# Weight-ring and combination storage in the gated retention products, Seven/Eight order, and the order of the two latent projections

A Trainium2 kernel in Tile, reviewed for correctness before it was run.

## The reference

~~~python
import math
import jax, jax.numpy as jnp
from jax import lax
import numpy as np
D_MODEL = 2048
BATCH = 1
SEQ = 256
DEPTH = 1
CHUNK = 64
Q_BLOCK = 128
EPS = 1e-6
ROPE_THETA = 10000.0
RET_HEADS = 8
RET_QK_DIM = 128
RET_V_DIM = 256
RET_QK_W = RET_HEADS * RET_QK_DIM
RET_V_W = RET_HEADS * RET_V_DIM
MLA_HEADS = 16
Q_LORA = 512
KV_LORA = 512
QK_NOPE = 128
QK_ROPE = 64
V_HEAD = 128
MLA_QK_DIM = QK_NOPE + QK_ROPE
MLA_V_W = MLA_HEADS * V_HEAD
D_FF = 4 * D_MODEL
IN_SPLITS = (RET_QK_W, RET_QK_W, RET_V_W, RET_V_W, Q_LORA, KV_LORA, QK_ROPE, D_MODEL, D_MODEL)
N_IN = sum(IN_SPLITS)
kernel_name = "hybrid_retention_mla_gated_encoder"
def _rmsnorm(x, g):
    x32 = x.astype(jnp.float32)
    y = x32 * lax.rsqrt(jnp.mean(x32 * x32, axis=-1, keepdims=True) + EPS)
    return (y * g.astype(jnp.float32)).astype(x.dtype)
def _rope(t, positions):
    half = t.shape[-1] // 2
    inv = ROPE_THETA ** (-jnp.arange(half, dtype=jnp.float32) / half)
    ang = positions.astype(jnp.float32)[..., None] * inv
    cos = jnp.cos(ang)[:, :, None, :]
    sin = jnp.sin(ang)[:, :, None, :]
    t32 = t.astype(jnp.float32)
    t1, t2 = t32[..., :half], t32[..., half:]
    out = jnp.concatenate([t1 * cos - t2 * sin, t2 * cos + t1 * sin], axis=-1)
    return out.astype(t.dtype)
def _retention(q, k, v):
    B, S, H, dk = q.shape
    dv = v.shape[-1]
    nc = S // CHUNK
    log_gamma = jnp.log(1.0 - 2.0 ** (-5.0 - jnp.arange(H, dtype=jnp.float32)))
    def to_chunks(t):
        return t.reshape(B, nc, CHUNK, H, t.shape[-1]).transpose(1, 0, 3, 2, 4)
    pos = jnp.arange(CHUNK, dtype=jnp.float32)
    lg = log_gamma[:, None]
    intra = jnp.exp(lg[..., None] * jnp.abs(pos[:, None] - pos[None, :]))
    q_dec = jnp.exp(lg * (pos + 1.0))
    k_dec = jnp.exp(lg * (CHUNK - 1.0 - pos))
    c_dec = jnp.exp(log_gamma * CHUNK)
    def step(state, inp):
        qi, ki, vi = inp
        s = jnp.einsum('bhnd,bhmd->bhnm', qi, ki) * intra
        o = (jnp.einsum('bhnm,bhme->bhne', s, vi)
             + jnp.einsum('bhnd,bhde->bhne', qi * q_dec[..., None], state))
        state = state * c_dec[:, None, None] + jnp.einsum(
            'bhmd,bhme->bhde', ki * k_dec[..., None], vi)
        return state, o
    state0 = jnp.zeros((B, H, dk, dv), jnp.float32)
    _, o = lax.scan(step, state0, (to_chunks(q), to_chunks(k), to_chunks(v)))
    return o.transpose(1, 0, 3, 2, 4).reshape(B, S, H, dv)
def _block_causal_attention(q, k, v, scale):
    B, S, H, dqk = q.shape
    nb = S // Q_BLOCK
    qb = q.reshape(B, nb, Q_BLOCK, H, dqk).transpose(1, 0, 2, 3, 4)
    key_chunk = jnp.arange(S) // CHUNK
    def one(args):
        qi, bi = args
        q_chunk = (bi * Q_BLOCK + jnp.arange(Q_BLOCK)) // CHUNK
        mask = key_chunk[None, :] <= q_chunk[:, None]
        s = jnp.einsum('bqhd,bkhd->bhqk', qi, k,
                       preferred_element_type=jnp.float32) * scale
        s = jnp.where(mask, s, -jnp.inf)
        p = jax.nn.softmax(s, axis=-1).astype(v.dtype)
        return jnp.einsum('bhqk,bkhe->bqhe', p, v)
    o = lax.map(one, (qb, jnp.arange(nb)))
    return o.transpose(1, 0, 2, 3, 4).reshape(B, S, H, v.shape[-1])
def _mixer(u, positions, w_in, ret_norm_g, w_ret_o, q_a_norm_g, w_q_b,
           kv_a_norm_g, w_kv_b, w_mla_o, w_out):
    B, S, _ = u.shape
    proj = u @ w_in
    offs = []
    acc = 0
    for w in IN_SPLITS[:-1]:
        acc += w
        offs.append(acc)
    (r_q, r_k, r_v, r_g, c_q, c_kv, k_pe, g_ret, g_mla) = jnp.split(proj, offs, axis=-1)
    rq = _rope(r_q.reshape(B, S, RET_HEADS, RET_QK_DIM), positions).astype(jnp.float32)
    rk = _rope(r_k.reshape(B, S, RET_HEADS, RET_QK_DIM), positions).astype(jnp.float32)
    rk = rk * (RET_QK_DIM ** -0.5)
    rv = r_v.reshape(B, S, RET_HEADS, RET_V_DIM).astype(jnp.float32)
    ry = _retention(rq, rk, rv)
    mu = jnp.mean(ry, axis=-1, keepdims=True)
    var = jnp.mean(jnp.square(ry - mu), axis=-1, keepdims=True)
    ry = ((ry - mu) * lax.rsqrt(var + EPS)).reshape(B, S, RET_V_W) * ret_norm_g.astype(jnp.float32)
    ry = ry.astype(u.dtype) * jax.nn.silu(r_g)
    y_ret = ry @ w_ret_o
    q = (_rmsnorm(c_q, q_a_norm_g) @ w_q_b).reshape(B, S, MLA_HEADS, MLA_QK_DIM)
    q_nope, q_pe = q[..., :QK_NOPE], _rope(q[..., QK_NOPE:], positions)
    kv = (_rmsnorm(c_kv, kv_a_norm_g) @ w_kv_b).reshape(B, S, MLA_HEADS, QK_NOPE + V_HEAD)
    k_nope, v = kv[..., :QK_NOPE], kv[..., QK_NOPE:]
    k_pe = _rope(k_pe.reshape(B, S, 1, QK_ROPE), positions)
    qf = jnp.concatenate([q_nope, q_pe], axis=-1)
    kf = jnp.concatenate([k_nope, jnp.broadcast_to(k_pe, (B, S, MLA_HEADS, QK_ROPE))], axis=-1)
    my = _block_causal_attention(qf, kf, v, MLA_QK_DIM ** -0.5)
    y_mla = my.reshape(B, S, MLA_V_W) @ w_mla_o
    merged = jax.nn.sigmoid(g_ret) * y_ret + jax.nn.sigmoid(g_mla) * y_mla
    return merged @ w_out
def setup_inputs(seed: int = 0) -> dict:
    key = jax.random.key(seed)
    ks = jax.random.split(key, 20)
    f32 = jnp.float32
    def nrm(k, shape, fan_in):
        return jax.random.normal(k, shape, f32) * (fan_in ** -0.5)
    def gain(k, shape):
        return 1.0 + 0.02 * jax.random.normal(k, shape, f32)
    x = jax.random.normal(ks[0], (BATCH, SEQ, D_MODEL), f32)
    start = jax.random.randint(ks[1], (BATCH, 1), 0, 4096, dtype=jnp.int32)
    positions = (start + jnp.arange(SEQ, dtype=jnp.int32)[None, :]).astype(jnp.int32)
    return {
        "x": x,
        "positions": positions,
        "norm_mix_g": gain(ks[2], (DEPTH, D_MODEL)),
        "w_in": nrm(ks[3], (DEPTH, D_MODEL, N_IN), D_MODEL),
        "ret_norm_g": gain(ks[4], (DEPTH, RET_V_W)),
        "w_ret_o": nrm(ks[5], (DEPTH, RET_V_W, D_MODEL), RET_V_W),
        "q_a_norm_g": gain(ks[6], (DEPTH, Q_LORA)),
        "w_q_b": nrm(ks[7], (DEPTH, Q_LORA, MLA_HEADS * MLA_QK_DIM), Q_LORA),
        "kv_a_norm_g": gain(ks[8], (DEPTH, KV_LORA)),
        "w_kv_b": nrm(ks[9], (DEPTH, KV_LORA, MLA_HEADS * (QK_NOPE + V_HEAD)), KV_LORA),
        "w_mla_o": nrm(ks[10], (DEPTH, MLA_V_W, D_MODEL), MLA_V_W),
        "w_out": nrm(ks[11], (DEPTH, D_MODEL, D_MODEL), D_MODEL),
        "norm_mlp_g": gain(ks[12], (DEPTH, D_MODEL)),
        "w_up": nrm(ks[13], (DEPTH, D_MODEL, D_FF), D_MODEL),
        "w_down": nrm(ks[14], (DEPTH, D_FF, D_MODEL), D_FF),
        "norm_f_g": gain(ks[15], (D_MODEL,)),
    }
def reference(x, positions, norm_mix_g, w_in, ret_norm_g, w_ret_o, q_a_norm_g, w_q_b,
              kv_a_norm_g, w_kv_b, w_mla_o, w_out, norm_mlp_g, w_up, w_down, norm_f_g):
    h = x
    for l in range(DEPTH):
        u = _rmsnorm(h, norm_mix_g[l])
        h = h + _mixer(u, positions, w_in[l], ret_norm_g[l], w_ret_o[l], q_a_norm_g[l],
                       w_q_b[l], kv_a_norm_g[l], w_kv_b[l], w_mla_o[l], w_out[l])
        z = _rmsnorm(h, norm_mlp_g[l]) @ w_up[l]
        h = h + jnp.square(jax.nn.relu(z)) @ w_down[l]
    return _rmsnorm(h, norm_f_g)
_drawn_inputs = setup_inputs
def setup_inputs(seed=0):
    import zlib
    import numpy as np
    out = dict(_drawn_inputs(seed))
    spreads = {}
    factors = {'norm_mix_g': 3.887,
     'ret_norm_g': 22.912,
     'q_a_norm_g': 24.533,
     'kv_a_norm_g': 26.908,
     'norm_mlp_g': 12.366,
     'norm_f_g': 20.905}
    for name, (base, spread) in spreads.items():
        noise = np.random.default_rng([zlib.crc32(name.encode()), seed]).standard_normal(out[name].shape)
        drawn = base * np.exp(spread * noise) if base else spread * noise
        out[name] = __import__('jax').numpy.asarray(drawn.astype(out[name].dtype))
    for name, factor in factors.items():
        out[name] = (out[name] * factor).astype(out[name].dtype)
    return out
~~~

## The kernel before

This version passed the check below.

Parts that the change does not touch are left out, as marked.

~~~python
import math
from contextlib import ExitStack
import numpy as np
import concourse.bass as bass
import concourse.bacc as bacc
import concourse.tile as tile
from concourse import mybir
from concourse._compat import with_exitstack
from concourse.bass_utils import run_bass_kernel_spmd
F32 = mybir.dt.float32
F32R = mybir.dt.float32r
BF16 = mybir.dt.bfloat16
I32 = mybir.dt.int32
AF = mybir.ActivationFunctionType
ALU = mybir.AluOpType
P = 128
S = 256
D = 2048
KT = D // P
LORA = 512
LT = LORA // P
RH = 8
MH = 16
CHUNK = 64
DFF = 8192
FT = DFF // P
SU = 3
SJ = KT // 2
ST = SU * 1024 // P
EARLY, LATE = 3, 2
AHEAD = 4
PAIRED = 6
MAKE = 7, 2 * EARLY + 18
SUMS = (4, 7, 10), (0, 1, 2)
MANUAL = {getattr(mybir.EngineType, n) for n in ('Activation', 'DVE', 'PE', 'SP', 'Pool')}
SSF = 68
DP = FT // 2
KP = KT // 2
FIRST, NEXT = (2, 4, 5), (1, 3, 5)
DS = (4, 7, 9, 12, 14, 17, 19, 22, 24, 27), (3, 5, 7, 9, 11, 13, 15, 17, 19, 21, 24, 27)
KEPT = 3
MORE = 3
EPS = 1e-6
QK_SCALE = float(192.0 ** -0.5)
LOWEST = -3.4e38
WARM = 8
MASKED = -3.0e38
MAGIC = 12582912.0
INV_2PI = float(np.float32(1.0 / (2.0 * math.pi)))
C1 = 6.25
C2 = 17.0 / 512.0
C3 = float(np.float32(2.0 * math.pi - C1 - C2))
PI_F = 3.1415925
V_MIX, V_RET, V_QA, V_KV, V_MLP, V_INV = 0, 16, 32, 36, 40, 56
N_VEC = 60
LEAD = S + 3 * P
LEAD_TILES = (0, 6, 12)
LEAD_CHUNKS = (0, 1, 2, 4, 6, 8, 10, 12, 14, 16)
C_ID, C_MASK = 0, 128
N_CONST = 512
# ... lines 61 to 68 left out
def _rope_cols():
# ... lines 70 to 73 left out
    c[:, 0] = np.tile(inv64, 2)
    c[:, 1] = np.tile(inv32, 4)
# ... lines 76 to 90 left out
def block_kernel(ctx: ExitStack, tc: tile.TileContext, A):
    nc = tc.nc
    V, SC, G, PE = nc.vector, nc.scalar, nc.gpsimd, nc.tensor
    act = ctx.enter_context(tc.tile_pool(name="act", bufs=6))
    wp = ctx.enter_context(tc.tile_pool(name="wp", bufs=3))
    cp = ctx.enter_context(tc.tile_pool(name="cp", bufs=1))
    pmm = ctx.enter_context(tc.tile_pool(name="pmm", bufs=4, space=bass.MemoryType.PSUM))
    pat = ctx.enter_context(tc.tile_pool(name="pat", bufs=4, space=bass.MemoryType.PSUM))
    def big(name, dt=F32, shape=(P, KT, S)):
        return act.tile(list(shape), dt, tag="act16", name=name)
    class Pair:
        def __init__(self, name):
            self.t = [big(f"{name}{i}", F32R, (P, KT // 2, 2, S)) for i in range(2)]
        def both(self, k):
            return self.t[k // 8][:, k % 8].rearrange("p j n -> p (j n)")
# ... lines 106 to 121 left out
    def mmps(name):
        return pmm.tile([P, 512], F32, tag="mm", name=name)
    def atps(name):
        return pat.tile([P, 512], F32, tag="at", name=name)
    uid = [0]
    def wtile(kind, shape):
        uid[0] += 1
        dt, bufs = (F32, 5) if kind == "raw" else (F32R, 4)
        return wp.tile(shape, dt, tag=kind, bufs=bufs, name=f"{kind}{uid[0]}")
    def weights(src, shape, into=None):
        raw = wtile("raw", shape)
        hi, lo = into or (wtile(kind, shape) for kind in ("hi", "lo"))
# ... lines 134 to 139 left out
    HK = KT // 2
    def t_pass1(out, w, x, k0, n, start):
        for k in range(n):
            PE.matmul(out, w[0][:, k], x.both(k0 + k), start=start and k == 0, stop=False)
    def t_pass2(out, w, x, k0, n, stop):
        for k in range(n):
            PE.matmul(out[:, :S], w[1][:, k], x.hi(k0 + k), start=False, stop=stop and k == n - 1)
    def t_half(out, src, x, half):
        w = weights(src[:, half * HK : (half + 1) * HK], [P, HK, P])
        t_pass1(out, w, x, half * HK, HK, half == 0)
        t_pass2(out, w, x, half * HK, HK, half == 1)
    def t_unit(out, src, x):
        ws = [weights(src[:, half * HK : (half + 1) * HK], [P, HK, P]) for half in range(2)]
        for half, w in enumerate(ws):
            t_pass1(out, w, x, half * HK, HK, half == 0)
        for half, w in enumerate(ws):
            t_pass2(out, w, x, half * HK, HK, half == 1)
    def lora_pair(src, x):
        hi, lo = weights(src, [P, 2, LT, P])
        ps = mmps(f"lt{uid[0]}")
        for i in range(2):
            out = ps[:, i * S : (i + 1) * S]
            for k in range(LT):
                PE.matmul(out, hi[:, i, k], x.hi(k), start=k == 0, stop=False)
                PE.matmul(out, hi[:, i, k], x.lo(k), start=False, stop=False)
            for k in range(LT):
                PE.matmul(out, lo[:, i, k], x.hi(k), start=False, stop=k == LT - 1)
            yield i, out
    def n_unit(outs, src, x, k0, nk, start, stop):
        for kh in range(0, nk, 2):
            w = weights(src[:, kh : kh + 2], [P, 2, 512])
            first, last = start and kh == 0, stop and kh == nk - 2
            for t, out in enumerate(outs):
                n_tile(out, w, x, t, k0 + kh, 2, first, last)
    def n_tile(out, w, x, t, k0, nk, start, stop):
        ts = slice(t * P, (t + 1) * P)
        for k in range(nk):
            PE.matmul(out, x.hi(k0 + k, ts), w[0][:, k], start=start and k == 0, stop=False)
            PE.matmul(out, x.lo(k0 + k, ts), w[0][:, k], start=False, stop=False)
        for k in range(nk):
            PE.matmul(out, x.hi(k0 + k, ts), w[1][:, k], start=False, stop=stop and k == nk - 1)
    PRODUCTS = ((3, 0, 0), (4, 0, 1), (2, 1, 0), (5, 1, 1), (6, 2, 0), (1, 2, 1), (7, 3, 0))
    def combine(pair, j, o):
# ... lines 183 to 198 left out
    class Combos:
        FORM = {2: 0, 5: 1, 6: 2, 4: 3}
        RAW = {1: (1, 0), 3: (0, 1), 7: (1, 1)}
        def __init__(self, name, pair):
            self.name, self.pair, self.t = name, pair, []
        def make(self, c):
            if c % 2 == 0:
                self.t.append(big(f"{self.name}{c // 2}", F32R, (P, KT // 4, 2, 4, P)))
            return combine(self.pair, 2 * c, self.t[-1][:, c % 2 * 2 : c % 2 * 2 + 2])
        def get(self, f, j):
            if f in self.RAW:
                k, t = self.RAW[f]
                ts = slice(t * P, (t + 1) * P)
                return self.pair.hi(2 * j + k, ts), self.pair.lo(2 * j + k, ts)
            o = self.t[j // 4][:, j % 4]
            return o[:, 0, self.FORM[f]], o[:, 1, self.FORM[f]]
    slot = [0]
    env = {}
    def rings(pool, more, sraw, forms):
        slot[0] = 0
        env.update(pool=pool, more=more, sraw=sraw, forms=forms)
    def pair(shape):
        pool, more = env["pool"], env["more"]
        slot[0] += 1
        if slot[0] % (4 + more) < 4:
            return [wtile(kind, shape) for kind in ("hi", "lo")]
        return [
            pool.tile(shape, F32R, tag=f"more{kind}", bufs=more, name=f"more{kind}{uid[0]}_{slot[0]}")
            for kind in ("hi", "lo")
        ]
    class Step:
        def __init__(self, qs, src, x, j, between, end):
            self.qs, self.src, self.x, self.j, self.between, self.end = qs, src, x, j, between, end
            self.ws = {}
        def load(self, part):
            if part:
                return
            self.rb = wtile("raw", [P, 2, 512])
            if env["sraw"]:
                self.ra = env["pool"].tile([P, 2, 512], F32, tag="sraw", bufs=2, name=f"sraw{uid[0]}")
            else:
                self.ra = wtile("raw", [P, 2, 512])
            nc.sync.dma_start(self.ra, self.src[:, :2])
            nc.sync.dma_start(self.rb, self.src[:, 2:])
            forms = env["forms"]
            self.fa, self.fb = (forms[:, (2 * self.j + i) % forms.shape[1]] for i in range(2))
        def prep(self, part):
            if part == 0:
# ... lines 247 to 259 left out
        def mm(self, part):
            if part == 0 and self.j == 0:
                self.qs.update({f: (mmps if f in (3, 4, 2, 5) else atps)(f"zs{uid[0]}{f}") for f in (3, 4, 2, 5, 6, 1, 7)})
            if part == 1:
                self.between()
            hi, lo = self.ws.pop(part)
            first, last = self.j == 0, self.j == SJ - 1
            for f, i, o in PRODUCTS:
                if i == part:
                    ah, al = self.x.get(f, self.j)
                    q = self.qs[f]
                    PE.matmul(q, ah, hi[:, o], start=first, stop=False)
                    PE.matmul(q, al, hi[:, o], start=False, stop=False)
                    PE.matmul(q, ah, lo[:, o], start=False, stop=last)
            if part == 3 and last:
                self.end()
    ROLE = {(0, 0): 0, (0, 1): 1, (1, 0): 4, (1, 1): 7}
    class Banks:
# ... lines 278 to 283 left out
        def add(self, f, a, w):
            if f not in self.q:
                self.q[f] = (mmps if (f in ROLE.values()) == (self.half == 0) else atps)(f"{self.name}{self.half}{f}")
                start = True
            else:
                start = False
            self.left[f] -= 1
            q, (ah, al), (wh, wl) = self.q[f], a, w
            PE.matmul(q, ah, wh, start=start, stop=False)
            PE.matmul(q, ah, wl, start=False, stop=False)
            PE.matmul(q, al, wh, start=False, stop=self.left[f] == 0)
    class Tokens:
        def __init__(self, pair, j, sets):
# ... lines 297 to 308 left out
    class Eight:
        def __init__(self, banks, src, h, into=None):
            self.banks, self.src, self.h, self.into, self.raw, self.ws = banks, src, h, into, {}, {}
        def load(self, part):
            if part == 0:
                self.h.load()
            self.raw[part] = wtile("raw", [P, 2, 512])
            nc.sync.dma_start(self.raw[part], self.src[:, 1:3] if part else self.src[:, 0::3])
        def prep(self, part):
            if part == 0:
                self.h.prep()
            if self.into:
                if part == 0:
                    self.over = big(f"over{uid[0]}", F32R, (P, 2, 2, 2, 512))
                hi, lo = self.over[:, part, 0], self.over[:, part, 1]
            else:
                hi, lo = pair([P, 2, 512])
            split(hi, lo, self.raw.pop(part))
            self.ws[part] = hi, lo
        def add(self, part, t, c):
            hi, lo = self.ws[part]
            i = c if part else 1 - c
            self.banks.add(ROLE[t, c], self.h.block(part, t), (hi[:, i], lo[:, i]))
        def mm(self, part):
            for t in range(2):
# ... lines 334 to 339 left out
    class Seven(Step):
        def __init__(self, banks, src, h, n, end=None):
            super().__init__(None, src, None, n, None, end)
            self.banks, self.h = banks, h
        def load(self, part):
            if part == 0:
# ... lines 346 to 354 left out
        def mm(self, part):
            hi, lo = self.ws.pop(part)
            for f, i, o in PRODUCTS:
                if i == part:
                    self.banks.add(f, self.h.get(f), (hi[:, o], lo[:, o]))
            if part == 3 and self.end:
                self.end()
    def partial(banks, tmp):
        q = banks.q
        def tt(o, a, b, op):
            V.tensor_tensor(out=o, in0=a, in1=b, op=op)
        t3, e, f, q5 = (tmp[:, i] for i in range(4))
        banks.rest = {(0, 0): q5, (0, 1): e, (1, 0): f, (1, 1): t3}
        SC.copy(t3, q[3])
        tt(e, q[6], t3, ALU.add)
# ... lines 370 to 374 left out
        yield
    later = []
    def soon(n):
        for entry in list(later):
            entry[0] -= 1
            if entry[0] < 0:
                later.remove(entry)
                entry[1]()
    def stream(parts, after):
        loaded = prepped = 0
        for n, (it, h) in enumerate(parts):
            ahead = AHEAD if n else 2
            while loaded < min(len(parts), n + ahead + 3):
                parts[loaded][0].load(parts[loaded][1])
                loaded += 1
            while prepped < min(len(parts), n + ahead + 1):
                parts[prepped][0].prep(parts[prepped][1])
                prepped += 1
            it.mm(h)
            after(n)
            soon(n)
    def product(parts, name, src, x, sets, tmp, at, done, order):
        count = sum(isinstance(p, Seven) for p, h in parts if h == 0)
        for half in range(2):
            banks = Banks(name, half, KP, len(at[half]))
            def end(banks=banks):
                sums = partial(banks, tmp)
                later.extend([2 * d + 1, lambda: next(sums)] for d in range(2))
            def last(part, banks=banks, half=half):
                if part:
                    for t in range(2):
                        for c in range(2):
                            later.append([2 * t + c, lambda t=t, c=c: done(banks, t, c, 2 * half + c)])
            s = list(range(sets.shape[1]))[: len(at[half])]
            n = [j for j in order if j not in s]
            for m in range(KP):
                if m in at[half]:
                    j = s.pop(0)
                    st = Seven(banks, src[half, j], Tokens(x, j, sets), count, end if m == max(at[half]) else None)
                    parts += [(st, h) for h in range(4)]
                    count += 1
                else:
                    j = n.pop(0)
                    st = Eight(banks, src[half, j], Tokens(x, j, sets))
                    parts += [(st, h) for h in range(2)]
            st.after = last
        return parts
    def s_end(qs, out, tmp):
        t3, e, f, q5 = (tmp[:, i] for i in range(4))
        c11, c12, c21, c22 = (out[:, t, c] for t in range(2) for c in range(2))
        def tt(eng, o, a, b, op=ALU.add):
# ... lines 426 to 441 left out
    def join(out, ps):
        t = rope_pool.tile([P, S], F32, tag="join", bufs=2, name="join")
        SC.copy(t, ps[:, S:])
        V.tensor_tensor(out=out, in0=ps[:, :S], in1=t, op=ALU.add)
    def joined(ps):
        t = rope_pool.tile([P, S], F32, tag="val", bufs=2, name="val")
        join(t, ps)
        return t
    def split(hi, lo, val, scale=None):
        if scale is None:
            SC.copy(hi, val)
            V.tensor_tensor(out=lo, in0=val, in1=hi.bitcast(F32), op=ALU.subtract)
        else:
            SC.activation(hi, val, AF.Copy, scale=scale)
            V.scalar_tensor_tensor(
                lo, in0=val, scalar=scale, in1=hi.bitcast(F32), op0=ALU.mult, op1=ALU.subtract
            )
    ones = cp.tile([P, P], F32, name="ones")
    G.memset(ones, 1.0)
    negh = cp.tile([P, 2], F32, name="negh")
    G.memset(negh, -0.5)
    halfpi = cp.tile([P, 1], F32, name="halfpi")
    G.memset(halfpi, math.pi / 2.0)
    warm = cp.tile([P, 1], F32, name="warm")
    SC.activation(warm, halfpi, AF.Copy)
    rctx = ExitStack()
    rope_pool = rctx.enter_context(tc.tile_pool(name="rope", bufs=2))
    cold = rope_pool.tile([P, 512], BF16, tag="cold", bufs=1, name="cold")
    V.memset(cold, 0.0)
    spin = atps("spin")
    for _ in range(WARM):
        PE.matmul(spin, cold[:, :P], cold, start=True, stop=True)
    xctx = ExitStack()
    xcp = xctx.enter_context(tc.tile_pool(name="xcp", bufs=1))
    xc = xcp.tile([P, 3, 2, 4, P], F32R, name="xc")
    ictx = ExitStack()
    ip = ictx.enter_context(tc.tile_pool(name="ip", bufs=1))
    def mm3(out, st, mv, start=True, stop=True):
        (sh, sl), (mh, ml) = st, mv
        PE.matmul(out, sh, mh, start=start, stop=False)
        PE.matmul(out, sh, ml, start=False, stop=False)
        PE.matmul(out, sl, mh, start=False, stop=stop)
    lead = [act.tile([P, 4096], F32, tag="act16", name=f"lead{i}") for i in range(3)]
    vec0 = lead[0][:, :N_VEC]
    x = Pair("x")
    posi = ip.tile([P, S], I32, name="posi")
# ... lines 488 to 513 left out
    vec = cp.tile([P, N_VEC], F32, name="vec")
    tc.keep_in_program_order(G.tensor_copy(vec, vec0))
    posf = ip.tile([P, S], F32, name="posf")
    angs = []
    def angles(j):
        ang = ip.tile([P, S], F32, name=f"ang{j}")
        V.tensor_scalar(ang, posf, vec[:, V_INV + j : V_INV + j + 1], None, op0=ALU.mult)
        kk = ip.tile([P, S], F32, name=f"kk{j}")
# ... lines 522 to 529 left out
    early = ip.tile([P, 6, S], F32, name="early")
    for j in range(3):
        join(early[:, j], firsts[j])
    con = cp.tile([P, N_CONST], F32, name="con")
# ... lines 534 to 536 left out
    def rms(out, ss, n, width):
        V.tensor_scalar(out, ss, 1.0 / n, EPS, op0=ALU.mult, op1=ALU.add)
        G.tensor_tensor(out=out, in0=out, in1=negh[:, :width], op=ALU.pow)
    firsts.append(mmps("first3"))
    t_half(firsts[3], A["w_rqk"][3], x, 0)
    t_half(firsts[3], A["w_rqk"][3], x, 1)
# ... lines 543 to 546 left out
    xn = ip.tile([P, 2, D], F32, name="xn")
    ssx = ip.tile([P, 2], F32, name="ssx")
# ... lines 549 to 551 left out
    load_x(0)
    lates = mmps("first4")
    t_unit(lates, A["w_rqk"][4], x)
    join(early[:, 4], lates)
    load_x(1)
    angles(1)
    lates = mmps("first5")
    t_unit(lates, A["w_rqk"][5], x)
    join(early[:, 5], lates)
    rx = cp.tile([P, 2], F32, name="rx")
    rms(rx, ssx, D, 2)
    rr = ip.tile([P, 2, P], F32, name="rr")
    for t in range(2):
        V.tensor_scalar(rr[:, t], ones, rx[:, t : t + 1], None, op0=ALU.mult)
    pb = atps("pb")
    for t in range(2):
        PE.matmul(pb[:, t * P : (t + 1) * P], rr[:, t], ident, start=True, stop=True)
    rxb = rope_pool.tile([P, S], F32, tag="rxb", bufs=1, name="rxb")
    V.tensor_copy(rxb, pb[:, :S])
    tabs = []
    def table(j):
        ang, kk = angs[j]
        sgn = vec[:, V_INV + 2 + j : V_INV + 3 + j]
        cos, sin = (
            (ip if j == 0 else rope_pool).tile([P, S], F32, tag=f"{name}{j}", bufs=1, name=f"{name}{j}")
# ... lines 577 to 586 left out
    def rope(out, ps, cos, sin, step):
        tmp = rope_pool.tile([P, S], F32, tag="rope", name="rope")
        for d in range(0, P, step):
            s = d + step if (d // step) % 2 == 0 else d - step
            V.tensor_tensor(
                out=tmp[d : d + step], in0=ps[s : s + step], in1=sin[s : s + step], op=ALU.mult
            )
        V.tensor_tensor(out=out, in0=ps, in1=cos, op=ALU.mult)
        V.tensor_tensor(out=out, in0=out, in1=tmp, op=ALU.add)
    qk = big("qk", shape=(P, 2, RH, S))
    for u in range(6, 2 * RH):
        if u in (8, 10):
            for _ in combine(x, u - 8, xc[:, u - 8 : u - 6 if u == 8 else 3]):
                pass
        ps = mmps(f"qk{u}")
        t_unit(ps, A["w_rqk"][u], x)
        if u < 12:
            rope(qk[:, u % 2, u // 2 - 3], early[:, u - 6], *tabs[0], 64)
        rope(qk[:, u % 2, u // 2], joined(ps), *tabs[0], 64)
    ictx.close()
    rv = big("rv", shape=(P, 2, D))
    def tokens(out, act):
        def done(banks, t, c, col):
            o = out[:, t, col * 512 : (col + 1) * 512]
            V.tensor_tensor(out=o, in0=banks.q[ROLE[t, c]], in1=banks.rest[t, c], op=ALU.add)
            later.append([1, lambda: SC.activation(o, o, act, scale=rx[:, t : t + 1])])
        return done
    def run(parts, after=lambda n: None):
        with tc.manual_schedule(engines=MANUAL):
            stream(parts, after)
            while later:
                soon(0)
    def room(name, more, sraw):
        ctx = ExitStack()
        pool = ctx.enter_context(tc.tile_pool(name=name, bufs=1))
        tmp = pool.tile([P, 4, 512], F32, name=f"{name}sums")
        rings(pool, more, sraw, pool.tile([P, 2, 2, 512], F32, name=f"{name}forms"))
        return ctx, tmp
    kctx, tmp = room("ka", 3, False)
    run(product([], "rv", A["w_rv"], x, xc, tmp, (FIRST, NEXT), tokens(rv, AF.Copy), range(KP)))
    kctx.close()
    ry = Pair("ry")
    def n_cols(name, src, x, c, between=()):
        pss = [mmps(f"{name}{c}{t}") for t in range(2)]
        todo = iter(between)
        for kq in range(4):
            n_unit(pss, src[4 * c + kq], x, 4 * kq, 4, kq == 0, kq == 3)
            fn = next(todo, None)
            if fn:
                fn()
        return pss
    with tc.tile_pool(name="rp", bufs=1) as rp:
        dec = rp.tile([P, RH, 256], F32, name="dec")
        nc.sync.dma_start(dec, A["dec"])
        preps, sgs, sds, ons = {}, {}, {}, {}
        def ret_gates():
            for g in range(RH // 2):
                pss = [mmps(f"rg{g}{t}") for t in range(2)]
                for kq in range(4):
                    for kh in range(2):
# ... lines 647 to 650 left out
                sgs[g] = rp.tile([P, 2, 512], F32, tag="sg", bufs=2, name=f"sg{g}")
# ... lines 652 to 654 left out
        def ret_prep(h):
            q, k = qk[:, 0, h], qk[:, 1, h]
            qs = rp.tile([P, 2, S], F32R, tag="qs", bufs=2, name=f"qs{h}")
            ks = rp.tile([P, 2, P], F32R, tag="ks", bufs=2, name=f"ks{h}")
            vs = rp.tile([P, 2, 2, S], F32R, tag="vs", bufs=2, name=f"vs{h}")
# ... lines 660 to 663 left out
        def ret_scores(h):
            q, k = qk[:, 0, h], qk[:, 1, h]
            qs, ks, _ = preps[h]
            pS = atps(f"rs{h}")
            mm3(pS[:, :S], (ks[:, 0], ks[:, 1]), (qs[:, 0], qs[:, 1]))
            PE.matmul(pS[:, S:384], k[:, P:], q[:, P:], start=True, stop=True)
            sd = rp.tile([P, 384], F32, tag="sd", bufs=2, name=f"sd{h}")
            V.tensor_tensor(out=sd[:, :S], in0=pS[:, :S], in1=dec[:, h], op=ALU.mult)
            V.tensor_tensor(out=sd[:, S:], in0=pS[:, S:384], in1=dec[:, h, :P], op=ALU.mult)
            sp = rp.tile([P, 2, 384], F32R, tag="sp", bufs=2, name=f"sp{h}")
            split(sp[:, 0], sp[:, 1], sd)
            sds[h] = sp
        def ret_values(h):
            sd = sds.pop(h)
            pO = atps(f"ro{h}")
            vs = preps.pop(h)[2]
            v0, v1 = ((vs[:, 0, t], vs[:, 1, t]) for t in range(2))
            s00, s01, s11 = ((sd[:, 0, b * P : b * P + P], sd[:, 1, b * P : b * P + P]) for b in range(3))
            mm3(pO[:, :S], s00, v0)
            mm3(pO[:, S:], s01, v0, stop=False)
            mm3(pO[:, S:], s11, v1, start=False)
            on = rp.tile([P, 2, S], F32, tag="on", bufs=3, name=f"on{h}")
            mv = rp.tile([P, 2, 2], F32, tag="mv", bufs=2, name=f"mv{h}")
            rs = rp.tile([P, 2], F32, tag="rs", bufs=2, name=f"rsd{h}")
            for t in range(2):
                st = rp.tile([P, 6], F32, tag="st", bufs=2, name=f"st{h}{t}")
# ... lines 690 to 703 left out
        def ret_out(h):
            on = ons.pop(h)
            sg = sgs[h // 2][:, :, h % 2 * S : h % 2 * S + S]
            V.tensor_tensor(out=on, in0=on, in1=sg, op=ALU.mult)
            pT = atps(f"rt{h}")
            for j in range(2):
                for t in range(2):
# ... lines 711 to 713 left out
                e = 2 * h + j
                split(ry.hi(e), ry.lo(e), pT[:, j * S : (j + 1) * S], scale=vec[:, V_RET + e : V_RET + e + 1])
        ret_prep(0)
        gates = ret_gates()
        for h in range(RH):
            next(gates)
            next(gates)
            ret_scores(h)
            if h + 1 < RH:
                ret_prep(h + 1)
            if h > 1:
                ret_out(h - 2)
            next(gates)
            next(gates)
            ret_values(h)
        m1 = big("m1", shape=(P, 2, D))
        ret_out(RH - 2)
        ret_out(RH - 1)
    kctx, tmp = room("kb", 3, False)
    yc = big("yc", F32R, (P, 3, 2, 4, P))
    def gated(banks, t, c, col):
        o, p = m1[:, t, col * 512 : (col + 1) * 512], banks.rest[t, c]
        V.tensor_tensor(out=p, in0=banks.q[ROLE[t, c]], in1=p, op=ALU.add)
        V.tensor_tensor(out=o, in0=o, in1=p, op=ALU.mult)
    parts = product([], "gr", A["w_gret"], x, xc, tmp, (FIRST, NEXT), tokens(m1, AF.Sigmoid), range(KP))
    making = iter([])
    def after(n):
        nonlocal making
        if n == 2:
            making = combine(ry, 0, yc[:, :2])
        elif n == 22:
            making = combine(ry, 2, yc[:, 2:])
        next(making, None)
    run(product(parts, "yr", A["w_ret_o"], ry, yc, tmp, (NEXT, NEXT), gated, range(KP)), after)
    kctx.close()
    with ExitStack() as mctx:
        cc = big("cc", F32R, shape=(P, 2 * LT, 2, S))
        kpe = rope_pool.tile([P, S], F32, tag="kpe", bufs=1, name="kpe")
        lp = ExitStack()
        lpool = lp.enter_context(tc.tile_pool(name="lp", bufs=1))
        def lora_norm(s, parts):
            n = len(parts) // 2
            cn = lpool.tile([P, 2, LORA], F32, name=f"cn{s}")
            ss = lpool.tile([P, 2, n], F32, name=f"ss{s}")
            for i, (t, c0, ps) in enumerate(parts):
                o = cn[:, t, c0 : c0 + ps.shape[1]]
                SC.activation(
                    o, ps, AF.Square, scale=rx[:, t : t + 1], accum_out=ss[:, t, i // 2 : i // 2 + 1]
                )
            r = lpool.tile([P, 2], F32, name=f"rc{s}")
            if n == 1:
                rms(r, ss[:, :, 0], LORA, 2)
            else:
                V.tensor_tensor(out=r, in0=ss[:, :, 0], in1=ss[:, :, 1], op=ALU.add)
                rms(r, r, LORA, 2)
            V.tensor_tensor(out=r, in0=r, in1=rx, op=ALU.mult)
            for t, c0, ps in parts:
                V.tensor_scalar(cn[:, t, c0 : c0 + ps.shape[1]], ps, r[:, t : t + 1], None, op0=ALU.mult)
            return cn
        def lora_turn(s, cn):
            for jj in range(2):
                pT = atps(f"lt{s}{jj}")
                for j in range(2):
                    k = 2 * jj + j
                    g = (V_QA, V_KV)[s] + k
                    for t in range(2):
                        o = j * S + t * P
                        PE.transpose(pT[:, o : o + P], cn[:, t, k * P : (k + 1) * P], ident)
                    o = cc[:, LT * s + k]
                    split(o[:, 0], o[:, 1], pT[:, j * S : (j + 1) * S], scale=vec[:, g : g + 1])
        pcq = [mmps(f"cq{t}") for t in range(2)]
        for k in range(0, KT, 2):
            w = weights(A["w_cq"][k // 2], [P, 2, 512])
            for t in range(2):
                n_tile(pcq[t], w, x, t, k, 2, k == 0, k == KT - 2)
        cn = lora_norm(0, [(t, 0, pcq[t]) for t in range(2)])
        pkv = [[mmps(f"kv{t}"), atps(f"kw{t}")] for t in range(2)]
        for k in range(0, KT, 2):
            for half in range(2):
                w = weights(A["w_ckv"][k // 2, half], [P, 2, 288])
                for t in range(2):
                    n_tile(pkv[t][half][:, :288], w, x, t, k, 2, k == 0, k == KT - 2)
            if k == 0:
                lora_turn(0, cn)
        kn = lpool.tile([P, 2, 2, 64], F32, name="kn")
        for t in range(2):
            for j in range(2):
                SC.activation(kn[:, t, j], pkv[t][1][:, 224:288], AF.Copy, scale=rx[:, t : t + 1])
        cn = lora_norm(1, [(t, 288 * j, pkv[t][j][:, : 288 - 64 * j]) for j in range(2) for t in range(2)])
        gm = big("gm", shape=(P, 2, D))
        def late_turn():
            lora_turn(1, cn)
            pk = atps("pk")
            for t in range(2):
                PE.transpose(pk[:, t * P : (t + 1) * P], kn[:, t].rearrange("p j n -> p (j n)"), ident)
            rope(kpe, pk[:, :S], *tabs[1], 32)
        late_turn()
        kctx, tmp = room("kc", 2, False)
        run(product([], "gm", A["w_gmla"], x, xc, tmp, (FIRST, NEXT), tokens(gm, AF.Sigmoid), range(KP)))
        kctx.close()
        lp.close()
        xctx.close()
        mp = mctx.enter_context(tc.tile_pool(name="mp", bufs=1))
        my = Pair("my")
        heads, probs, outs = {}, {}, {}
        vkp = big("vkp", F32R, (P, 8, 512))
        kps = vkp[:, 4].rearrange("p (j n) -> p j n", j=2)
        split(kps[:, 0], kps[:, 1], kpe)
        def mla_scores(h):
            q0, qs, k0, ks = heads.pop(h)
            pe0, ps = heads[h // 2, "pe"]
            b = slice(64 * (h % 2), 64 * (h % 2) + 64)
            pS = atps(f"ms{h}")
            PE.matmul(pS[:, :P], q0, k0, start=True, stop=False)
            PE.matmul(pS[:, :P], pe0[b, :P], kpe[b, :P], start=False, stop=True)
            mm3(pS[:, P:384], (qs[:, 0], qs[:, 1]), (ks[:, 0], ks[:, 1]), stop=False)
            mm3(pS[:, P:384], (ps[b, 0], ps[b, 1]), (kps[b, 0], kps[b, 1]), start=False)
            pr = mp.tile([P, 384], F32, tag="pr", bufs=3, name=f"pr{h}")
            mx = mp.tile([P, 4], F32, tag="mx", bufs=4, name=f"mx{h}")
            parts = (slice(0, P), slice(P, 384))
            for j, sl in enumerate(parts):
                V.tensor_tensor_reduce(
                    pr[:, sl], pS[:, sl], mask[:, sl], QK_SCALE, LOWEST, ALU.add, ALU.max, mx[:, j : j + 1]
                )
            V.tensor_scalar(mx[:, :2], mx[:, :2], -1.0, None, op0=ALU.mult)
# ... lines 839 to 847 left out
        def mla_turn(h):
            pr = probs[h]
            pT = atps(f"mt{h}")
            for b in range(3):
                PE.transpose(pT[:, b * P : (b + 1) * P], pr[:, b * P : (b + 1) * P], ident)
            pt = mp.tile([P, P], F32, tag="pt", bufs=2, name=f"pt{h}")
            SC.copy(pt, pT[:, S:384])
            pp = mp.tile([P, 2, S], F32R, tag="pp", bufs=2, name=f"pp{h}")
            split(pp[:, 0], pp[:, 1], pT[:, :S])
            probs[h] = pt, pp
        def mla_values(h):
            pt, pp = probs.pop(h)
            vs, v1 = heads[h // 4, "v"]
            if h % 2 == 0:
                outs[h // 2] = atps(f"my{h}")
            pm = outs[h // 2]
            o = (h % 2) * S
            es = slice(h % 4 * P, (h % 4 + 1) * P)
            mm3(pm[:, o : o + S], (vs[:, 0, es], vs[:, 1, es]), (pp[:, 0], pp[:, 1]))
            PE.matmul(pm[:, o + P : o + S], v1[:, es], pt, start=False, stop=True, skip_group_check=True)
            if h % 2 == 1:
                pv = outs.pop(h // 2).rearrange("p (j n) -> p j n", j=2)
                split(*my.span(h - 1, 2), pv)
        cq, ckv = Lora(cc[:, :LT]), Lora(cc[:, LT:])
        mg = Pair("mg")
        mo = {}
        def mla_projections(g):
            j0 = 2 * (g % 2)
            for i, ps in lora_pair(A["w_qpe"][g // 2, :, j0 : j0 + 2], cq):
                pe = mp.tile([P, S], F32, tag="pe", bufs=3, name=f"pe{g}{i}")
# ... lines 878 to 882 left out
            for jj in range(2):
                js = slice(2 * jj, 2 * jj + 2)
                qh = []
                for i, ps in lora_pair(A["w_qn"][g, :, js], cq):
                    h = 4 * g + 2 * jj + i
                    q0 = mp.tile([P, P], F32, tag="q0", bufs=6, name=f"q0{h}")
                    qs = mp.tile([P, 2, P], F32R, tag="qs", bufs=6, name=f"qs{h}")
# ... lines 890 to 893 left out
                for i, ps in lora_pair(A["w_kn"][g, :, js], ckv):
                    h = 4 * g + 2 * jj + i
                    k0 = mp.tile([P, P], F32, tag="k0", bufs=6, name=f"k0{h}")
                    ks = mp.tile([P, 2, S], F32R, tag="ks", bufs=6, name=f"ks{h}")
# ... lines 898 to 907 left out
            v1 = mp.tile([P, 512], F32, tag="v1", bufs=2, name=f"v1{g}")
            SC.copy(v1, pss[1])
            heads[g, "v"] = vs, v1
        def mo_part(c, kp):
            src = A["w_mla_o"][4 * c + kp // 2][:, kp % 2 * 2 : kp % 2 * 2 + 2]
            n_unit(mo[c], src, my, 2 * kp, 2, kp == 0, kp == 7)
# ... lines 914 to 921 left out
        SLOTS = (
# ... lines 923 to 982 left out
    zp = ctx.enter_context(tc.tile_pool(name="zp", bufs=1))
    hidd = ctx.enter_context(tc.tile_pool(name="hidd", bufs=1, space=bass.MemoryType.DRAM))
    hc = Combos("hc", hT)
    ssh = cp.tile([P, 2, 4], F32, name="ssh")
    rh2 = cp.tile([P, 2], F32, name="rh2")
# ... lines 988 to 1004 left out
    hid = [hidd.tile([P, 2, S], F32, name=f"hid{i}") for i in range(FT // 2)]
# ... lines 1006 to 1009 left out
    def square(pair, ps):
        t = zp.tile([P, 2, S], F32, tag="hs", bufs=5, name=f"hs{pair}")
        SC.activation(t, ps.rearrange("p (j n) -> p j n", j=2), AF.Relu)
        store(pair, 0, t)
    class Unit:
# ... lines 1015 to 1033 left out
        def evict(self):
            pair, n = divmod(ST + self.i, 2)
            t = zp.tile([P, 2, S], F32, tag="hs", bufs=5, name=f"hs{pair}{n}")
# ... lines 1037 to 1052 left out
    def step(u, j, qs):
        def end():
            sums = s_end(qs, zo[:, 0].rearrange("p (t c) n -> p t c n", t=2), zo[:, 1])
            next(sums)
# ... lines 1057 to 1091 left out
    hp = ctx.enter_context(tc.tile_pool(name="hp", bufs=1))
    combs, sets = {}, {}
    ssf = cp.tile([P, 2, SSF], F32, name="ssf")
    rf = cp.tile([P, 2], F32, name="rf")
    class Hidden:
        def __init__(self, j):
            self.j = j
        def load(self):
            self.raw = hp.tile([P, 2, S], F32, tag="hl", bufs=4, name=f"hl{uid[0]}")
            nc.sync.dma_start(self.raw, hid[self.j])
        def prep(self):
            self.t = hp.tile([P, 2, 2, S], F32R, tag="dd", bufs=4, name=f"dd{uid[0]}")
            split(self.t[:, 0], self.t[:, 1], self.raw)
        def mix(self):
            self.q = None
            if self.j not in sets:
# ... lines 1108 to 1111 left out
                self.q = q = hp.tile([P, 4, P], F32, tag="dq", bufs=1, name=f"dq{uid[0]}")
# ... lines 1113 to 1146 left out
    def scale(t, c):
        h = residual(0, t, c)
        V.tensor_tensor(out=h, in0=h, in1=gt[:, 0, c * 512 : (c + 1) * 512], op=ALU.mult)
    def placed(order, was, at):
        s = [order[m] for m in was]
        n = [j for j in order if j not in s]
        s += [n.pop(DP // 2 - 2) for _ in range(len(at) - len(was))]
        return [(s if m in at else n).pop(0) for m in range(DP)]
    def sums(t, n):
        r = rf[:, t : t + 1]
        if n == 2:
# ... lines 1158 to 1175 left out
    for half, banks in enumerate(both):
        at = DS[half]
        def end(banks=banks):
            sums = partial(banks, gt[:, 1].rearrange("p (i n) -> p i n", i=4))
            def spread(t):
# ... lines 1181 to 1198 left out
    def after(n):
        nonlocal making, zo, keep, hn2, gt
        if n == 0:
            mlp_turn(3)
            keep = hidd.tile([P, 2, D], F32, name="hnkeep")
# ... lines 1204 to 1261 left out
def kernel(x, positions, norm_mix_g, w_in, ret_norm_g, w_ret_o, q_a_norm_g, w_q_b,
# ... lines 1263 to 1304 left out
    A = {
        n: nc.dram_tensor(n, a.shape, mybir.dt.from_np(a.dtype), kind="ExternalInput").ap()
        for n, a in ins.items()
    }
    A["out"] = nc.dram_tensor("out", (S, D), F32, kind="ExternalOutput").ap()
# ... lines 1310 to 1314 left out
~~~

## The change

The two chained products of the retention gate and output take their extra hi/lo weight pairs from one spare 16 KiB activation slot. This shortens the ring to six pairs and moves the Strassen combinations `yc` into the small pool that is freed afterwards. The seven-product steps of the first half move together to positions 3, 4 and 5, and the combinations of `ry` are made later in the stream. The key/value latent projection now runs before the query one, so its norm, transposes and rope are covered by the query matmuls.

~~~diff
--- before.py
+++ after.py
@@ -35,9 +35,9 @@
 MANUAL = {getattr(mybir.EngineType, n) for n in ('Activation', 'DVE', 'PE', 'SP', 'Pool')}
 SSF = 68
 DP = FT // 2
 KP = KT // 2
-FIRST, NEXT = (2, 4, 5), (1, 3, 5)
+FIRST, RET, NEXT = (3, 4, 5), (3, 4, 5), (1, 3, 5)
 DS = (4, 7, 9, 12, 14, 17, 19, 22, 24, 27), (3, 5, 7, 9, 11, 13, 15, 17, 19, 21, 24, 27)
 KEPT = 3
 MORE = 3
 EPS = 1e-6
@@ -213,16 +213,20 @@
             o = self.t[j // 4][:, j % 4]
             return o[:, 0, self.FORM[f]], o[:, 1, self.FORM[f]]
     slot = [0]
     env = {}
-    def rings(pool, more, sraw, forms):
-        slot[0] = 0
-        env.update(pool=pool, more=more, sraw=sraw, forms=forms)
+    def rings(pool, more, sraw, forms, big=None):
+        slot[0] = -1
+        env.update(pool=pool, more=more, sraw=sraw, forms=forms, big=big)
     def pair(shape):
         pool, more = env["pool"], env["more"]
         slot[0] += 1
         if slot[0] % (4 + more) < 4:
             return [wtile(kind, shape) for kind in ("hi", "lo")]
+        if env["big"]:
+            t = env["big"][:, slot[0] % (4 + more) - 4]
+            n = math.prod(shape[1:])
+            return [t[:, i, :n].rearrange("p (a b) -> p a b", a=shape[1]) for i in range(2)]
         return [
             pool.tile(shape, F32R, tag=f"more{kind}", bufs=more, name=f"more{kind}{uid[0]}_{slot[0]}")
             for kind in ("hi", "lo")
         ]
@@ -396,11 +400,12 @@
     def product(parts, name, src, x, sets, tmp, at, done, order):
         count = sum(isinstance(p, Seven) for p, h in parts if h == 0)
         for half in range(2):
             banks = Banks(name, half, KP, len(at[half]))
-            def end(banks=banks):
+            def end(banks=banks, half=half):
                 sums = partial(banks, tmp)
-                later.extend([2 * d + 1, lambda: next(sums)] for d in range(2))
+                late = max(at[half]) > KP - 3
+                later.extend([d if late else 2 * d + 1, lambda: next(sums)] for d in range(2))
             def last(part, banks=banks, half=half):
                 if part:
                     for t in range(2):
                         for c in range(2):
@@ -615,15 +620,15 @@
         with tc.manual_schedule(engines=MANUAL):
             stream(parts, after)
             while later:
                 soon(0)
-    def room(name, more, sraw):
+    def room(name, more, sraw, big=None):
         ctx = ExitStack()
         pool = ctx.enter_context(tc.tile_pool(name=name, bufs=1))
         tmp = pool.tile([P, 4, 512], F32, name=f"{name}sums")
-        rings(pool, more, sraw, pool.tile([P, 2, 2, 512], F32, name=f"{name}forms"))
-        return ctx, tmp
-    kctx, tmp = room("ka", 3, False)
+        rings(pool, more, sraw, pool.tile([P, 2, 2, 512], F32, name=f"{name}forms"), big)
+        return ctx, pool, tmp
+    kctx, kp, tmp = room("ka", 3, False)
     run(product([], "rv", A["w_rv"], x, xc, tmp, (FIRST, NEXT), tokens(rv, AF.Copy), range(KP)))
     kctx.close()
     ry = Pair("ry")
     def n_cols(name, src, x, c, between=()):
@@ -725,24 +730,25 @@
                 ret_out(h - 2)
             next(gates)
             next(gates)
             ret_values(h)
+        spare = big("spare", F32R, (P, 2, 2, 1024))
         m1 = big("m1", shape=(P, 2, D))
         ret_out(RH - 2)
         ret_out(RH - 1)
-    kctx, tmp = room("kb", 3, False)
-    yc = big("yc", F32R, (P, 3, 2, 4, P))
+    kctx, kp, tmp = room("kb", 2, False, spare)
+    yc = kp.tile([P, 3, 2, 4, P], F32R, name="yc")
     def gated(banks, t, c, col):
         o, p = m1[:, t, col * 512 : (col + 1) * 512], banks.rest[t, c]
         V.tensor_tensor(out=p, in0=banks.q[ROLE[t, c]], in1=p, op=ALU.add)
         V.tensor_tensor(out=o, in0=o, in1=p, op=ALU.mult)
-    parts = product([], "gr", A["w_gret"], x, xc, tmp, (FIRST, NEXT), tokens(m1, AF.Sigmoid), range(KP))
+    parts = product([], "gr", A["w_gret"], x, xc, tmp, (RET, NEXT), tokens(m1, AF.Sigmoid), range(KP))
     making = iter([])
     def after(n):
         nonlocal making
-        if n == 2:
+        if n == 14:
             making = combine(ry, 0, yc[:, :2])
-        elif n == 22:
+        elif n == 26:
             making = combine(ry, 2, yc[:, 2:])
         next(making, None)
     run(product(parts, "yr", A["w_ret_o"], ry, yc, tmp, (NEXT, NEXT), gated, range(KP)), after)
     kctx.close()
@@ -780,36 +786,36 @@
                         o = j * S + t * P
                         PE.transpose(pT[:, o : o + P], cn[:, t, k * P : (k + 1) * P], ident)
                     o = cc[:, LT * s + k]
                     split(o[:, 0], o[:, 1], pT[:, j * S : (j + 1) * S], scale=vec[:, g : g + 1])
-        pcq = [mmps(f"cq{t}") for t in range(2)]
-        for k in range(0, KT, 2):
-            w = weights(A["w_cq"][k // 2], [P, 2, 512])
-            for t in range(2):
-                n_tile(pcq[t], w, x, t, k, 2, k == 0, k == KT - 2)
-        cn = lora_norm(0, [(t, 0, pcq[t]) for t in range(2)])
-        pkv = [[mmps(f"kv{t}"), atps(f"kw{t}")] for t in range(2)]
+        pkv = [[mmps(f"kv{t}"), mmps(f"kw{t}")] for t in range(2)]
         for k in range(0, KT, 2):
             for half in range(2):
                 w = weights(A["w_ckv"][k // 2, half], [P, 2, 288])
                 for t in range(2):
                     n_tile(pkv[t][half][:, :288], w, x, t, k, 2, k == 0, k == KT - 2)
-            if k == 0:
-                lora_turn(0, cn)
         kn = lpool.tile([P, 2, 2, 64], F32, name="kn")
         for t in range(2):
             for j in range(2):
                 SC.activation(kn[:, t, j], pkv[t][1][:, 224:288], AF.Copy, scale=rx[:, t : t + 1])
         cn = lora_norm(1, [(t, 288 * j, pkv[t][j][:, : 288 - 64 * j]) for j in range(2) for t in range(2)])
-        gm = big("gm", shape=(P, 2, D))
         def late_turn():
             lora_turn(1, cn)
             pk = atps("pk")
             for t in range(2):
                 PE.transpose(pk[:, t * P : (t + 1) * P], kn[:, t].rearrange("p j n -> p (j n)"), ident)
             rope(kpe, pk[:, :S], *tabs[1], 32)
-        late_turn()
-        kctx, tmp = room("kc", 2, False)
+        pcq = [atps(f"cq{t}") for t in range(2)]
+        for k in range(0, KT, 2):
+            w = weights(A["w_cq"][k // 2], [P, 2, 512])
+            for t in range(2):
+                n_tile(pcq[t], w, x, t, k, 2, k == 0, k == KT - 2)
+            if k == 2:
+                late_turn()
+        cq = lora_norm(0, [(t, 0, pcq[t]) for t in range(2)])
+        lora_turn(0, cq)
+        gm = big("gm", shape=(P, 2, D))
+        kctx, kp, tmp = room("kc", 2, False)
         run(product([], "gm", A["w_gmla"], x, xc, tmp, (FIRST, NEXT), tokens(gm, AF.Sigmoid), range(KP)))
         kctx.close()
         lp.close()
         xctx.close()
~~~

## The check

The check is the build for the chip, then a run in the instruction-level simulator with its race detector on. The run must end, and the outputs must be finite and agree with the reference within bounds. The ways it can end:

A. it passes
B. a data race: two accesses to the same memory (SBUF, PSUM or DRAM) that nothing orders, a PSUM bank conflict among them
C. a semaphore race: a wait that different increments can meet, or an increment or clear that is not ordered with a wait and can change what the wait sees
D. deadlock or hang: instructions wait on each other for ever, whether the build finds the cycle, the simulator stops, or the run times out
E. NaN or inf turns up in an output or on the way
F. wrong values: finite, but they differ from the reference by more than the check allows
G. a read of memory that was never written or still holds another tile's data, or an access out of bounds
H. the build refuses the kernel: no space, an operand or instruction that the hardware rules do not allow, or a check of the builder such as low-precision accumulation
I. the chip stops the program with an error

## The review, before the run

**Spare ring.** `spare` is `(P, 2, 2, 1024)` F32R, which is 16 KiB and exactly one act16 slot. With `more=2`, `slot[0] % 6` is 4 or 5, so the index `- 4` is 0 or 1. For `[P, 2, 512]`, `n` is 1024 and fills the last dimension.
- The count starts at -1, so the first pair is slot 0 and takes a `wtile`.
- `hi` and `lo` are F32R views. `hi.bitcast(F32)` already works on views elsewhere (`split(sp[:, 0], sp[:, 1], sd)`).
- The parameter `big` hides the function `big` only in `rings` and `room`, and neither calls it.

**Overwriting spare in place.** Prep runs through item n+4 before `it.mm(n)`, so five pairs are live and the ring has six. The split into a reused region needs only the matmuls of n-2, which PE has already been given. Tile tracks the overlap inside the tile, so the PE reads and the later ACT/DVE writes are ordered. `kc` already ran with a ring of six.

**Act16 slots (6).** During retention the live tiles are x0, x1, qk, rv, ry0 and ry1. qk and rv die with the last `ret_prep` and `ret_scores`. `spare` is first written at prep item 4, and `m1` only near the end of the first half, so the order matches the free slots. After the run spare, ry0 and ry1 are free for `cc` and `gm`. The count equals the old one with `yc`.

**SBUF space.** The old `kb` held 8 + 8 + 24 = 40 KiB. The new one holds 8 + 8 + 12 (`yc`) = 28 KiB. Pools still close in LIFO order.

**PSUM banks in `product`.** Each half is still 22 parts, because three Sevens take 12 and five Eights take 10. The last Seven still ends at part 17, so `partial` runs at 18 and 20, before part 22 needs the `at` banks. The `done` calls run at 21 to 24, and the `mm` banks are wanted from 24 to 26, as before. `late` needs `max(at) > 5` and is false for `FIRST`, `RET` and `NEXT`.

**Raw ring (5).** The old order asked for six raws at n=0. The new one asks for five at n=0, and five again at n=1 (items 3, 4 and 5 plus two for item 6). Back-to-back Sevens existed already at 4 and 5, with the same `forms` buffers.

**Latent projections.** `pkv` takes all four `mm` banks and `pcq` takes two `at` banks. `late_turn` uses the other two in turn. Each transpose tile has a different bank from the open cq groups, so no start flag clears a partial sum; the Trainium skill's PSUM page makes that clearing whole-bank within the written quadrants.
- `late_turn` closes over `cn`, and the query norm is stored in `cq`, so `cn` still means s=1.
- `cq` is rebound to `Lora(...)` before the heads use it.
- `kn` and `cn` are written before `late_turn` is called.
- All `pkv` readers precede `kc`.

**Least trusted place.** The first `combine(ry, 0, yc[:, :2])` now starts at n=14 and is replaced at n=26. It gets 12 `next` calls where it had 20. Its body is not shown. If it has more than 12 segments, the tail of sets 0 and 1 would never be written, and the Seven at part 46 or 52 would read unwritten `yc`. Four forms per set, made for both sets at once or with one yield per form and set, fit in 12. The second call has one set and runs from 26, while set 2 is first read at 58, which is ample.

A smaller doubt is a call of `room` in the hidden lines that still unpacks two values. The three visible calls are all updated.

**Numerics.** Only the summation order moves. `Banks` still receives the same count of Sevens, so start and stop stay right.

Chances: A 82, B 2, C 1, D 4, E 1, F 2, G 5, H 3, I 0.

Forecast: A

## The result

The version passed the check.

## An earlier try

An earlier version of this change gave wrong values:

~~~text
output 0 (1, 256, 2048): relative error 2.059e-01 (under 2e-2 is asked for); farthest at (0, 127, 1041): 26.350643157958984 for -3.6633777618408203
~~~

From that version to this one:

~~~diff
--- before.py
+++ after.py
@@ -30,19 +30,19 @@
 EARLY, LATE = 3, 2
 AHEAD = 4
 PAIRED = 6
 MAKE = 7, 2 * EARLY + 18
 SUMS = (4, 7, 10), (0, 1, 2)
 MANUAL = {getattr(mybir.EngineType, n) for n in ('Activation', 'DVE', 'PE', 'SP', 'Pool')}
 SSF = 68
 DP = FT // 2
 KP = KT // 2
-FIRST, RET, NEXT = (2, 4, 5), (3, 4, 6), (1, 3, 5)
+FIRST, RET, NEXT = (3, 4, 5), (3, 4, 5), (1, 3, 5)
 DS = (4, 7, 9, 12, 14, 17, 19, 22, 24, 27), (3, 5, 7, 9, 11, 13, 15, 17, 19, 21, 24, 27)
 KEPT = 3
 MORE = 3
 EPS = 1e-6
 QK_SCALE = float(192.0 ** -0.5)
 LOWEST = -3.4e38
 WARM = 8
 MASKED = -3.0e38
 MAGIC = 12582912.0
@@ -208,26 +208,30 @@
         def get(self, f, j):
             if f in self.RAW:
                 k, t = self.RAW[f]
                 ts = slice(t * P, (t + 1) * P)
                 return self.pair.hi(2 * j + k, ts), self.pair.lo(2 * j + k, ts)
             o = self.t[j // 4][:, j % 4]
             return o[:, 0, self.FORM[f]], o[:, 1, self.FORM[f]]
     slot = [0]
     env = {}
-    def rings(pool, more, sraw, forms):
-        slot[0] = 0
-        env.update(pool=pool, more=more, sraw=sraw, forms=forms)
+    def rings(pool, more, sraw, forms, big=None):
+        slot[0] = -1
+        env.update(pool=pool, more=more, sraw=sraw, forms=forms, big=big)
     def pair(shape):
         pool, more = env["pool"], env["more"]
         slot[0] += 1
         if slot[0] % (4 + more) < 4:
             return [wtile(kind, shape) for kind in ("hi", "lo")]
+        if env["big"]:
+            t = env["big"][:, slot[0] % (4 + more) - 4]
+            n = math.prod(shape[1:])
+            return [t[:, i, :n].rearrange("p (a b) -> p a b", a=shape[1]) for i in range(2)]
         return [
             pool.tile(shape, F32R, tag=f"more{kind}", bufs=more, name=f"more{kind}{uid[0]}_{slot[0]}")
             for kind in ("hi", "lo")
         ]
     class Step:
         def __init__(self, qs, src, x, j, between, end):
             self.qs, self.src, self.x, self.j, self.between, self.end = qs, src, x, j, between, end
             self.ws = {}
         def load(self, part):
@@ -391,21 +395,22 @@
                 parts[prepped][0].prep(parts[prepped][1])
                 prepped += 1
             it.mm(h)
             after(n)
             soon(n)
     def product(parts, name, src, x, sets, tmp, at, done, order):
         count = sum(isinstance(p, Seven) for p, h in parts if h == 0)
         for half in range(2):
             banks = Banks(name, half, KP, len(at[half]))
-            def end(banks=banks):
+            def end(banks=banks, half=half):
                 sums = partial(banks, tmp)
-                later.extend([2 * d + 1, lambda: next(sums)] for d in range(2))
+                late = max(at[half]) > KP - 3
+                later.extend([d if late else 2 * d + 1, lambda: next(sums)] for d in range(2))
             def last(part, banks=banks, half=half):
                 if part:
                     for t in range(2):
                         for c in range(2):
                             later.append([2 * t + c, lambda t=t, c=c: done(banks, t, c, 2 * half + c)])
             s = list(range(sets.shape[1]))[: len(at[half])]
             n = [j for j in order if j not in s]
             for m in range(KP):
                 if m in at[half]:
@@ -610,25 +615,25 @@
             o = out[:, t, col * 512 : (col + 1) * 512]
             V.tensor_tensor(out=o, in0=banks.q[ROLE[t, c]], in1=banks.rest[t, c], op=ALU.add)
             later.append([1, lambda: SC.activation(o, o, act, scale=rx[:, t : t + 1])])
         return done
     def run(parts, after=lambda n: None):
         with tc.manual_schedule(engines=MANUAL):
             stream(parts, after)
             while later:
                 soon(0)
-    def room(name, more, sraw):
+    def room(name, more, sraw, big=None):
         ctx = ExitStack()
         pool = ctx.enter_context(tc.tile_pool(name=name, bufs=1))
         tmp = pool.tile([P, 4, 512], F32, name=f"{name}sums")
-        rings(pool, more, sraw, pool.tile([P, 2, 2, 512], F32, name=f"{name}forms"))
-        return ctx, tmp
-    kctx, tmp = room("ka", 3, False)
+        rings(pool, more, sraw, pool.tile([P, 2, 2, 512], F32, name=f"{name}forms"), big)
+        return ctx, pool, tmp
+    kctx, kp, tmp = room("ka", 3, False)
     run(product([], "rv", A["w_rv"], x, xc, tmp, (FIRST, NEXT), tokens(rv, AF.Copy), range(KP)))
     kctx.close()
     ry = Pair("ry")
     def n_cols(name, src, x, c, between=()):
         pss = [mmps(f"{name}{c}{t}") for t in range(2)]
         todo = iter(between)
         for kq in range(4):
             n_unit(pss, src[4 * c + kq], x, 4 * kq, 4, kq == 0, kq == 3)
             fn = next(todo, None)
@@ -720,23 +725,24 @@
             next(gates)
             ret_scores(h)
             if h + 1 < RH:
                 ret_prep(h + 1)
             if h > 1:
                 ret_out(h - 2)
             next(gates)
             next(gates)
             ret_values(h)
+        spare = big("spare", F32R, (P, 2, 2, 1024))
         m1 = big("m1", shape=(P, 2, D))
         ret_out(RH - 2)
         ret_out(RH - 1)
-    kctx, tmp = room("kb", 3, False)
-    yc = big("yc", F32R, (P, 3, 2, 4, P))
+    kctx, kp, tmp = room("kb", 2, False, spare)
+    yc = kp.tile([P, 3, 2, 4, P], F32R, name="yc")
     def gated(banks, t, c, col):
         o, p = m1[:, t, col * 512 : (col + 1) * 512], banks.rest[t, c]
         V.tensor_tensor(out=p, in0=banks.q[ROLE[t, c]], in1=p, op=ALU.add)
         V.tensor_tensor(out=o, in0=o, in1=p, op=ALU.mult)
     parts = product([], "gr", A["w_gret"], x, xc, tmp, (RET, NEXT), tokens(m1, AF.Sigmoid), range(KP))
     making = iter([])
     def after(n):
         nonlocal making
         if n == 14:
@@ -802,19 +808,19 @@
         for k in range(0, KT, 2):
             w = weights(A["w_cq"][k // 2], [P, 2, 512])
             for t in range(2):
                 n_tile(pcq[t], w, x, t, k, 2, k == 0, k == KT - 2)
             if k == 2:
                 late_turn()
         cq = lora_norm(0, [(t, 0, pcq[t]) for t in range(2)])
         lora_turn(0, cq)
         gm = big("gm", shape=(P, 2, D))
-        kctx, tmp = room("kc", 2, False)
+        kctx, kp, tmp = room("kc", 2, False)
         run(product([], "gm", A["w_gmla"], x, xc, tmp, (FIRST, NEXT), tokens(gm, AF.Sigmoid), range(KP)))
         kctx.close()
         lp.close()
         xctx.close()
         mp = mctx.enter_context(tc.tile_pool(name="mp", bufs=1))
         my = Pair("my")
         heads, probs, outs = {}, {}, {}
         vkp = big("vkp", F32R, (P, 8, 512))
         kps = vkp[:, 4].rearrange("p (j n) -> p j n", j=2)
~~~

## Which parts matter

Each of these was run through the same check:

- the change without its part at lines 225 to 402 (from `return [`) of the kernel before: passed the check

## Why

The counters of the deferred work are the riskiest place, because nothing but emission order puts `next(sums)` before `done`. `done` reads `banks.rest[t, c]`, which are slices of `tmp` filled by `partial`. Tile keeps program order between conflicting accesses, so a read emitted too early simply takes the value that stands there.

**This version.** With `RET = (3, 4, 5)` the half runs as follows:
- Parts 0 to 5 are Eights, 6 to 17 are the three Sevens, and 18 to 21 are Eights.
- `end` is called at part 17 and appends the counts 1 and 3. `soon` already decrements once in that trip and fires below zero, so the two stages run at 18 and 20.
- `last` appends the counts 0 to 3 at part 21, so `done` runs at 21, 22, 23 and 24. Both stages come first.
- `NEXT` also ends with position 5, so the second half has the same margin.

**Earlier try.** With `RET = (3, 4, 6)` the last Seven is parts 16 to 19.
- The stages then run at 20 and 22, but the first `done` (t=0, c=0) still runs at 21, before the second stage.
- That would spoil tokens 0 to 127 of one gate block, and the worst reported place is token 127.
- The error was finite, which fits an intermediate value left in `tmp` by the first stage.
- What each stage writes is left out, so this remains an inference.

**Run with a part left out.** Lines 225 to 402 cover the `env["big"]` branch and the `late` rule. Without both, the kernel passed. Here `max(at[half]) > KP - 3` is 5 > 5, false for `FIRST`, `RET` and `NEXT`, so `late` changes nothing in this version. It would give stages at 19 and 20 for a position of 6, but that combination was not run. The spare ring is not needed for right values either. Without it the extra pairs come from the pool, and `kb` holds 8 + 8 + 12 + 16 = 44 KiB, which fitted.

**Spare ring.** `slot[0] = -1` makes the first pair slot 0, so items 4 and 5 take `spare` halves 0 and 1. At trip n, `prep` reaches item n+4, whose storage was last read by item n-2. Those matmuls are already emitted, and Tile orders the new split behind them inside the one tile. A ring of four hand-indexed places would let item n+4 overwrite item n before `it.mm(n)`. Not run.

**Combinations.** `combine(ry, 0, yc[:, :2])` gets the trips 14 to 25, twelve `next` calls, before it is replaced at 26. The first Seven of `yr` is part 46, and the third, which needs set 2, is part 58. The pass shows twelve calls are enough; the body of `combine` is left out. A start too late would leave forms unwritten. Not run.

**Latent projections.** `pkv` holds the four `mm` banks and `pcq` two `at` banks. `late_turn` rotates three tiles through the other two `at` banks. Its transposes therefore never touch a bank with an open `cq` sum. The Trainium skill's PSUM page says a starting write clears the accumulate bits of the whole bank in the quadrants it writes.

**Not settled.** Between the earlier try and this version `FIRST`, `RET`, the slot start, the ring length and the home of `yc` all changed. No run changes `RET` alone.

## On a chip

A simulator pass does not show whether the new order is faster on a chip; nothing shown measures that. Accuracy of the activations is also open: the Trainium skill's ScalarE page describes them as table cubics with per-function error budgets.

## The review in hindsight

The forecast of A was right. The deciding step was the count in "The last Seven still ends at part 17, so `partial` runs at 18 and 20" together with "The `done` calls run at 21 to 24". Those numbers close exactly the ordering that breaks when the last Seven sits at position 6 and the stages are queued with the counts 1 and 3. The review also saw that `late` is false for all three position sets, which agrees with the run that passed without it.

One real weakness is that it used the stage times only to argue that banks are free before part 22. It did not say that `done` reads `banks.rest`, so that stage two must be emitted before the first `done`, in trip 21. That is the tighter limit, with a margin of one part, and it is visible in `tokens`, `gated` and `partial`.

The place it trusted least, the twelve `next` calls of `combine`, was a fair doubt over left-out lines and turned out harmless.

## What to carry to other kernels

When steps of a software pipeline are moved, recount every deferred action with real trip numbers, including the decrement in the trip where it is queued. Check producer against consumer as well as buffer release, because a framework that orders by program order cannot mend a read that was emitted first. When a hand-indexed ring replaces pool tiles, compare its length with the furthest prepare-ahead distance, since no slot allocation holds the writer back in emission order.
